# A change to a kernel

A Trainium2 kernel in raw Bass. Each change is traced through the code before it is run; then its result is given, and at the end why.

## The inputs

From the reference program:

~~~python
D_MODEL = 1024
BATCH = 1
SEQ = 1024
DEPTH = 1
BRANCH_WIDTH = D_MODEL // 2
N_BRANCHES = 3
GM_CHUNK = 128
GM_GROUPS = 8
GM_GROUP_DIM = BRANCH_WIDTH // GM_GROUPS
DN_HEADS = 4
DN_HEAD_DIM = BRANCH_WIDTH // DN_HEADS
DN_CHUNK = 64
CONV_WIDTH = 4
SB_HEADS = 8
SB_HEAD_DIM = BRANCH_WIDTH // SB_HEADS
SB_BLOCK = 128
D_FF = 4 * D_MODEL
NORM_EPS = 1e-6
PROJ_SIZES = (BRANCH_WIDTH, BRANCH_WIDTH, BRANCH_WIDTH, BRANCH_WIDTH, BRANCH_WIDTH, BRANCH_WIDTH, DN_HEADS, DN_HEADS, BRANCH_WIDTH, BRANCH_WIDTH, BRANCH_WIDTH, N_BRANCHES * D_MODEL)
P_IN = 9 * BRANCH_WIDTH + 2 * DN_HEADS + N_BRANCHES * D_MODEL
kernel_name = "hybrid_gated_gmlp_deltanet_stickbreaking"
_drawn_inputs = setup_inputs
def setup_inputs(seed: int = 0) -> dict:
    key = jax.random.key(seed)
    ks = jax.random.split(key, 16)
    f32 = jnp.float32
    nrm = lambda k, shp: jax.random.normal(k, shp, f32)
    x = nrm(ks[0], (BATCH, SEQ, D_MODEL))
    norm_g = 1.0 + 0.05 * nrm(ks[1], (DEPTH, 4, D_MODEL))
    w_in = nrm(ks[2], (DEPTH, D_MODEL, P_IN)) * D_MODEL ** -0.5
    b_in = 0.01 * nrm(ks[3], (DEPTH, P_IN))
    sgu_ln_g = 1.0 + 0.05 * nrm(ks[4], (DEPTH, BRANCH_WIDTH))
    sgu_ln_b = 0.01 * nrm(ks[5], (DEPTH, BRANCH_WIDTH))
    w_spatial = nrm(ks[6], (DEPTH, GM_GROUPS, GM_CHUNK, GM_CHUNK)) * GM_CHUNK ** -0.5
    b_spatial = 1.0 + 0.05 * nrm(ks[7], (DEPTH, GM_GROUPS, GM_CHUNK))
    conv_w = nrm(ks[8], (DEPTH, CONV_WIDTH, 3 * BRANCH_WIDTH)) * CONV_WIDTH ** -0.5
    a_log = jnp.log(jax.random.uniform(ks[9], (DEPTH, DN_HEADS), f32, 1.0, 16.0))
    dt = jnp.exp(jax.random.uniform(ks[10], (DEPTH, DN_HEADS), f32, float(np.log(1e-3)), float(np.log(1e-1))))
    dt_bias = dt + jnp.log(-jnp.expm1(-dt))
    dn_norm_g = 1.0 + 0.05 * nrm(ks[11], (DEPTH, DN_HEAD_DIM))
    w_branch = nrm(ks[12], (DEPTH, N_BRANCHES, BRANCH_WIDTH, D_MODEL)) * BRANCH_WIDTH ** -0.5
    w_out = nrm(ks[13], (DEPTH, D_MODEL, D_MODEL)) * D_MODEL ** -0.5
    w_ff1 = nrm(ks[14], (DEPTH, D_MODEL, D_FF)) * D_MODEL ** -0.5
    w_ff2 = nrm(ks[15], (DEPTH, D_FF, D_MODEL)) * D_FF ** -0.5
    return {"x": x, "norm_g": norm_g, "w_in": w_in, "b_in": b_in,
            "sgu_ln_g": sgu_ln_g, "sgu_ln_b": sgu_ln_b, "w_spatial": w_spatial, "b_spatial": b_spatial,
            "conv_w": conv_w, "a_log": a_log, "dt_bias": dt_bias, "dn_norm_g": dn_norm_g,
            "w_branch": w_branch, "w_out": w_out, "w_ff1": w_ff1, "w_ff2": w_ff2}
def setup_inputs(seed=0):
    import zlib
    import numpy as np
    out = dict(_drawn_inputs(seed))
    spreads = {}
    factors = {'b_in': 4.605, 'sgu_ln_g': 4.056, 'sgu_ln_b': 8.0, 'b_spatial': 2.834, 'dn_norm_g': 2.815}
    for name, (base, spread) in spreads.items():
        noise = np.random.default_rng([zlib.crc32(name.encode()), seed]).standard_normal(out[name].shape)
        drawn = base * np.exp(spread * noise) if base else spread * noise
        out[name] = jnp.asarray(drawn.astype(out[name].dtype))
    for name, factor in factors.items():
        out[name] = (out[name] * factor).astype(out[name].dtype)
    return out
~~~

## The kernel

This version passes the check below. Parts that the changes do not touch are left out, as marked.

~~~python
import concourse.bass as bass
from concourse import mybir
from contextlib import ExitStack
import numpy as np
P = 128
D = 1024
S = 1024
KT = D // P
HALF = 512
BW = 512
EPS = 1e-6
NCH = S // P
# ... lines 13 to 18 left out
PAIR_FF = 40
# ... lines 20 to 23 left out
ROW_GATE01 = 28
# ... lines 25 to 31 stand in the diff
V_BIN = V_NORM + 32
# ... lines 33 to 42 left out
def hybrid_decoder_layer(nc, xT, w_stream, w_bd, w_spT, cols_in, consts_in, outT):
# ... lines 44 to 47 left out
    yT = nc.dram_tensor("branch_outputs", (12, P, S), f32, kind="Internal").ap()
    x1T = nc.dram_tensor("residual", (KT, P, S), f32, kind="Internal").ap()
    top = ExitStack()
    scope = [top]
    def sb(name, shape, dt=f32):
        return scope[0].enter_context(nc.sbuf_tensor(name, shape, dt))
    def sem(name):
        return top.enter_context(nc.semaphore(name))
# ... lines 56 to 62 stand in the diff
        w_hi = [sb(f"w_hi{s}", [P, KT, P], f32r) for s in range(2)]
        w_lo = [sb(f"w_lo{s}", [P, KT, P], f32r) for s in range(2)]
        act_hi = sb("act_hi", [P, KT, S], f32r)
        act_lo = sb("act_lo", [P, KT, S], f32r)
# ... lines 67 to 74 left out
        scope[0] = ExitStack()
# ... lines 76 to 84 stand in the diff
            bd = sb("bd", [P, NCH, 8])
# ... lines 86 to 106 left out
        d_X, d_B, d_r = d_gB, d_bB, d_eg
        d_o = d_cv[2]
        scope[0] = ExitStack()
        with scope[0]:
# ... lines 111 to 119 left out
            a_from = sb("a_from", [P, P], f32r)
            a_ones = sb("a_ones", [P, P], f32r)
# ... lines 122 to 127 left out
        with scope[0]:
            g_w = sb("g_w", [P, 8, P])
            g_v = sb("g_v", [P, 4, S])
            g_u = sb("g_u", [P, 4, S])
            g_sq = [sb(f"g_sq{s}", [P, HALF]) for s in range(2)]
# ... lines 133 to 139 left out
        with scope[0]:
            y_hi = sb("y_hi", [P, 12, S], f32r)
            y_lo = sb("y_lo", [P, 12, S], f32r)
# ... lines 143 to 145 left out
        outer = ExitStack()
# ... lines 147 to 165 stand in the diff
        g_bank = [bank("gemm0"), bank("gemm1")]
        z_bank = [bank("z0"), bank("z1")]
        c_bank = bank("cumsum")
# ... lines 169 to 174 stand in the diff
        lo_ready = [sem(f"lo_ready{s}") for s in range(2)]
        blk_done = [sem(f"blk_done{s}") for s in range(2)]
        half_ready = sem("half_ready")
        bank_read = [sem(f"bank_read{s}") for s in range(2)]
        stored = [sem(f"stored{s}") for s in range(2)]
# ... lines 180 to 188 stand in the diff
        use = [sem(f"use{s}") for s in range(2)]
        small = sem("small")
        bd_mm, wbd_zero, bdT_ready = sem("bd_mm"), sem("wbd_zero"), sem("bdT_ready")
        w_sq, w_added = sem("w_sq"), sem("w_added")
# ... lines 193 to 207 left out
        pad_zero = sem("pad_zero")
# ... lines 209 to 223 stand in the diff
            eng.sem_inc(apart, 1)
# ... lines 225 to 230 stand in the diff
            sp.dma_start(w_raw[s][:], w_stream[n, s]).then_inc(raw_loaded[s], 16)
        def split_hi(act, n, s, first=False):
# ... lines 233 to 235 left out
            nc.scalar.activation(w_hi[s][:], w_raw[s][:].rearrange("p (k c) -> p k c", k=KT), ACT.Copy).then_inc(hi_ready[s], 1)
        def split_lo(dve, n, s):
            dve.wait_ge(hi_ready[s], n + 1)
            nc.vector.tensor_tensor(w_lo[s][:], w_raw[s][:].rearrange("p (k c) -> p k c", k=KT),
                                    w_hi[s][:].bitcast(f32), ALU.subtract).then_inc(lo_ready[s], 1)
# ... lines 241 to 249 left out
        def product_half(pe, n, s, hf, a_hi, a_lo, fills, ready=None):
            pe.wait_ge(bank_read[hf], 1 + fills)
            for k in range(KT):
                if ready is not None and hf == 0:
                    pe.wait_ge(*ready(k))
                product_step(pe, n, s, hf, k, a_hi, a_lo)
# ... lines 256 to 280 left out
        def pe_block(pe, n, s, a_hi, a_lo, extra):
            for hf in range(2):
                product_half(pe, n, s, hf, a_hi, a_lo, 2 * n + s + extra)
        MIX_BRANCH = 12
# ... lines 285 to 296 left out
        def pe_beside(pe, b):
            for step in b.steps():
# ... lines 299 to 301 left out
                if k == 0:
                    pe.wait_ge(bank_read[hf], 1 + 2 * n + s)
# ... lines 304 to 315 left out
        def dve_beside(dve, b):
            for step in b.steps():
# ... lines 318 to 362 stand in the diff
                nc.scalar.activation(out[:, HALF * hf:HALF * hf + HALF], d_bank[hf][:], ACT.Ln, scale=scale, bias=eps).then_inc(ln_ready, 1)
            act.wait_ge(ln_ready, 2 * i + 2)
            nc.scalar.activation(out[:], out[:], ACT.Exp, scale=-0.5).then_inc(rstd_ready, 1)
# ... lines 366 to 386 left out
        DN_FUNCS = (ACT.Identity, ACT.Identity, ACT.Gelu)
# ... lines 388 to 393 stand in the diff
            for r in range(4):
                sp.dma_start(x_sb[:, 2 * r:2 * r + 2, :], xT[2 * r:2 * r + 2].rearrange("k p s -> p k s")).then_inc(x_in[r], 16)
            sp.dma_start(cols[:], cols_in).then_inc(loaded, 16)
            sp.dma_start(consts[:], consts_in).then_inc(loaded, 16)
            sp.dma_start(wbd[:], w_bd).then_inc(loaded, 16)
# ... lines 399 to 440 left out
            for r in range(2):
                sp.dma_start(g_v[:, 2 * r:2 * r + 2, :], pT[ROW_V[r]:ROW_V[r] + 2].rearrange("k p s -> p k s")).then_inc(g_load, 16)
# ... lines 443 to 445 left out
            for b in range(8):
                sp_block(sp, PAIR_SG + b // 2, b % 2)
                if b >= 4:
                    sp.wait_ge(g_out, b - 3)
                    sp.dma_start(yT[b - 4], g_y[b % 2][:]).then_inc(g_store[b % 2], 16)
            for s in range(2):
                sp.wait_ge(g_store[s], 32)
# ... lines 453 to 460 stand in the diff
                    load_weights(sp, n + 1, s)
                    for r in range(4):
# ... lines 463 to 465 left out
                        sp.wait_ge(bank_read[hf], 1 + 2 * PAIR_BR + 12 * i + 2 * q + dd)
                        sp.dma_start(gate[r % 2][:], pT[row, :, HALF * hf:HALF * hf + HALF]).then_inc(gate_ld[r % 2], 16)
            end_phase(sp, 5)
            with sp.Fori(0, 4) as i:
                for s in range(2):
# ... lines 471 to 480 stand in the diff
            with sp.Fori(PAIR_FF, N_PAIRS - 1) as n:
# ... lines 482 to 506 stand in the diff
            act.wait_ge(small, 3)
# ... lines 508 to 512 left out
            for h in range(4):
                last = nc.scalar.activation(bt[3][:, h, :], cols[:, V_ALOG + h:V_ALOG + h + 1].broadcast_to([P, NCH]), ACT.Exp)
            last.then_inc(small, 1)
            act_block(act, N_SB - 1, 0, ACT.Identity)
            act.wait_ge(small, 12)
# ... lines 518 to 524 stand in the diff
            with act.Fori(0, 4) as i:
                b = Beside(PAIR_AT + 2 * i, AT_SLOTS, (ACT.Identity,) * 2)
                act_beside(act, b)
                for hf in range(2):
                    act.wait_ge(at_vt, 2 * i + hf + 1)
                    src = z_bank[hf][:].rearrange("p (n c) -> p n c", c=P)
# ... lines 531 to 535 left out
                def copy_z(x):
# ... lines 537 to 539 left out
                    nc.scalar.activation(a_z[x % 4][:, cols_of(x)], z_bank[x % 2][:, cols_of(x)], ACT.Copy, scale=0.125).then_inc(z_read, 1)
# ... lines 541 to 647 left out
            for b in range(4):
                for hf in range(2):
# ... lines 650 to 653 left out
                    nc.scalar.activation(g_sq[x % 2][:], g_v[:, b, HALF * hf:HALF * hf + HALF], ACT.Square).then_inc(g_act, 1)
                    act_beside(act, b8)
            act.wait_ge(g_pe, 10)
            for hf in range(2):
                nc.scalar.activation(g_rstd[:, HALF * hf:HALF * hf + HALF], d_bank[hf][:], ACT.Ln, scale=1.0 / BW, bias=eps).then_inc(g_chain, 1)
# ... lines 659 to 661 left out
            for b in range(4):
                for hf in range(2):
                    act.wait_ge(g_pe, 10 + 4 * b + hf + 1)
                    if b:
                        act.wait_ge(g_pe, 10 + 4 * b)
                    nc.scalar.activation(g_vt[:, 4 * hf:4 * hf + 4, :], z_bank[hf][:].rearrange("p (n c) -> p n c", c=P), ACT.Copy).then_inc(g_act, 1)
                act_beside(act, b8)
# ... lines 669 to 675 stand in the diff
                    n, s = PAIR_BR + 3 * i + q // 2, q % 2
# ... lines 677 to 681 left out
                    if q % 3 == 2:
                        for dd in range(2):
# ... lines 684 to 686 left out
                            nc.scalar.activation(tile_of(act_hi, d), m_acc[:, dd, :], ACT.Copy).then_inc(mh_ready, 1)
            end_phase(act, 5)
            exp_ln_tables()
            with act.Fori(0, 4) as i:
                for s in range(2):
                    n = PAIR_OUT + i
                    for hf in range(2):
                        wait_half(act, n, s, hf, 2 * n + s + HALF_BRANCH)
                        settle(act)
                        nc.scalar.activation(tile_of(mixed, 2 * i + s)[:, HALF * hf:HALF * hf + HALF], g_bank[hf][:], ACT.Copy).then_inc(bank_read[hf], 1)
                    split_hi(act, n + 1, s)
                    act.wait_ge(w_added, 2 * i + s + 1)
                    for hf in range(2):
                        act.wait_ge(bank_read[hf], 1 + 2 * n + s + 1 + MIX_BRANCH)
# ... lines 701 to 711 stand in the diff
                settle(act)
                nc.scalar.activation(tile_of(f_hi, blk)[:, HALF * hf:HALF * hf + HALF], f_t[hf][:], ACT.Copy).then_inc(f_hr, 1)
            def ff_group(g, last=False):
                with act.Fori(0, 4) as i:
                    for s in range(2):
                        n = PAIR_FF + 8 * g + i
                        for hf in range(2):
                            c = 16 * g + 4 * i + 2 * s + hf
                            wait_half(act, n, s, hf, 2 * n + s + HALF_BRANCH)
                            act.wait_ge(f_lr, 1 + 16 * g + 4 * i + 2 * s)
# ... lines 722 to 742 stand in the diff
                    pe_block(pe, i, s, act_hi, act_lo, 0)
            pe.wait_ge(small, 2)
            for hf in range(2):
                t = slice(HALF * hf, HALF * hf + HALF)
                for k in range(KT):
                    nc.tensor.matmul(z_bank[hf][:], wbd_parts[:, k, :], act_hi[:, k, t], start=(k == 0), stop=False)
                    last = nc.tensor.matmul(z_bank[hf][:], wbd_parts[:, k, :], act_lo[:, k, t], start=False, stop=(k == KT - 1))
# ... lines 750 to 753 left out
            for n in range(NCH):
                for part in range(2):
                    last = nc.tensor.matmul(c_bank[:, 8 * n:8 * n + 8], bdT[:, P * n:P * n + P], ident[0:16, 8 * part:8 * part + 8],
                                            start=(part == 0), stop=(part == 1))
            last.then_inc(bd_mm, 1)
            pe_block(pe, N_SB - 1, 0, act_hi, act_lo, 0)
# ... lines 760 to 766 stand in the diff
                pe_beside(pe, b)
                pe.wait_ge(at_loaded, 64 * i + 64)
                for hf in range(2):
                    for n in range(4):
                        last = nc.tensor.transpose(z_bank[hf][:, P * n:P * n + P], a_vT[:, P * (4 * hf + n):P * (4 * hf + n) + P], ident)
# ... lines 772 to 808 left out
                for x in range(NST + LAG):
# ... lines 810 to 812 left out
                    if 1 <= x < NST + 1:
# ... lines 814 to 820 stand in the diff
                    pe_beside(pe, b)
# ... lines 822 to 825 left out
                for j, sq in enumerate((d_eg, d_dt)):
# ... lines 827 to 833 stand in the diff
                    for g in range(2):
# ... lines 835 to 869 left out
                for n in range(NCH):
# ... lines 871 to 875 left out
                    nc.tensor.matmul(d_bank[0][:, 0:P], d_TT[:, n, :], d_vb[:, n, :], start=True, stop=False)
                    nc.tensor.matmul(d_bank[0][:, 0:P], d_wt[:, n, :], d_S[:], start=False, stop=True).then_inc(dn_scan_mm, 1)
# ... lines 878 to 880 left out
                    nc.tensor.matmul(d_bank[0][:, P:2 * P], d_kt[:, n, :], d_vn[:], start=True, stop=True).then_inc(dn_scan_mm, 1)
                    beside()
# ... lines 883 to 905 stand in the diff
            for b in range(4):
                pe.wait_ge(g_chain, 13 + 4 * b + 2)
                for hf in range(2):
# ... lines 909 to 913 left out
                    last.then_inc(g_pe, 1)
                pe_beside(pe, b8)
                pe.wait_ge(g_act, 8 + 2 * b + 2)
                for hf in range(2):
                    if b:
                        pe.wait_ge(g_out, b)
                    for m in range(4):
                        for e in range(2):
                            last = nc.tensor.matmul(d_bank[hf][64 * e:64 * e + 64, P * m:P * m + P],
# ... lines 923 to 955 stand in the diff
                    for s in range(2):
# ... lines 957 to 967 stand in the diff
            dve.wait_ge(small, 1)
            nc.vector.tensor_tensor(wbd_parts[:, :, 8:16], wbd[:], wbd_parts[:, :, 0:8].bitcast(f32), ALU.subtract).then_inc(small, 1)
            dve.wait_ge(rstd_ready, 1)
            normalised(dve, 0, x_sb, V_NORM, rstd0, hbuf)
# ... lines 972 to 980 left out
            nc.vector.tensor_tensor(bd[:], c_bank[:, 0:64].rearrange("p (n c) -> p n c", c=8),
                                    cols[:, None, V_BBD:V_BBD + 8].broadcast_to([P, NCH, 8]), ALU.add).then_inc(small, 1)
# ... lines 983 to 1177 left out
            with dve.Fori(0, 2) as i:
                for q in range(6):
                    n, s = PAIR_BR + 3 * i + q // 2, q % 2
                    for r in range(4):
                        dd, hf = divmod(r, 2)
                        acc = m_acc[:, dd, HALF * hf:HALF * hf + HALF]
# ... lines 1184 to 1190 left out
                        added = 16 * i + 8 * (q // 3) + 4 * (q % 3 - 1) + r
                        if first:
                            dve.wait_ge(ml_ready, 1 + 4 * i + 2 * (q // 3))
                        else:
                            dve.wait_ge(m_added, added)
                        nc.vector.tensor_tensor(acc if first else m_t[:], g_bank[hf][:], gate[hf][:], ALU.mult).then_inc(bank_read[hf], 1)
                        if not first:
                            dve.wait_ge(bank_read[hf], 1 + 2 * PAIR_BR + uses + 1)
                            nc.vector.tensor_tensor(acc, acc, m_t[:], ALU.add).then_inc(m_added, 1)
                    split_lo(dve, n + 1, s)
                    if q % 3 == 2:
                        for dd in range(2):
                            d = 4 * i + 2 * (q // 3) + dd
# ... lines 1204 to 1224 stand in the diff
            def ff_group(g, first=False, last=False):
                with dve.Fori(0, 4) as i:
                    for s in range(2):
                        n = PAIR_FF + 8 * g + i
                        for hf in range(2):
                            c = 16 * g + 4 * i + 2 * s + hf
                            t = slice(HALF * hf, HALF * hf + HALF)
                            dve.wait_ge(bank_read[hf], 1 + 2 * n + s + 1 + MIX_BRANCH)
                            nc.vector.tensor_tensor(f_t[hf][:], f_t[hf][:], f_t[hf][:], ALU.mult).then_inc(f_sqr, 1)
                            dve.wait_ge(f_hr, c + 1)
                            nc.vector.tensor_tensor(tile_of(f_lo, 2 * i + s)[:, t], f_t[hf][:], tile_of(f_hi, 2 * i + s)[:, t].bitcast(f32),
                                                    ALU.subtract).then_inc(f_lr, 1)
                        split_lo(dve, n + 1, s)
                def add_pair(i, split):
                    for s in range(2):
                        n = PAIR_FF + 8 * g + 4 + i
                        for hf in range(2):
                            acc = tile_of(mixed, 2 * i + s)[:, HALF * hf:HALF * hf + HALF]
                            wait_half(dve, n, s, hf, 2 * n + s + HALF_BRANCH)
                            if first:
                                nc.vector.tensor_copy(acc, g_bank[hf][:]).then_inc(bank_read[hf], 1)
                            else:
# ... lines 1247 to 1252 stand in the diff
                    add_pair(3, False)
            ff_group(0, first=True)
            with dve.Fori(1, 3) as g:
# ... lines 1256 to 1271 stand in the diff
            with pool.Fori(0, 4) as i:
                for x in range(NST + 2):
                    if x >= 2 and is_diag(STEPS[x - 2][0], STEPS[x - 2][2]):
# ... lines 1275 to 1277 left out
                        nc.gpsimd.tensor_tensor(a_A[u][:, j, c:c + P], a_A[u][:, j, c:c + P], up_strict, ALU.mult).then_inc(a_masked, 1)
                    if 1 <= x < NST and not group_of(x - 1)[2]:
# ... lines 1280 to 1283 left out
                        nc.gpsimd.tensor_tensor(a_R_lo[(x - 1) % 2][:, c:HALF], a_R[(x - 1) % 2][:, c:HALF],
                                                a_R_hi[(x - 1) % 2][:, c:HALF].bitcast(f32), ALU.subtract).then_inc(r_ready, 1)
                    if x < NST and not group_of(x)[2]:
# ... lines 1287 to 1295 left out
                        else:
# ... lines 1297 to 1299 left out
                            nc.gpsimd.tensor_tensor(a_R[x % 2][:, c:HALF], a_R[(x - 1) % 2][:, c:HALF], a_sp[x % 3][:, c:HALF], ALU.add).then_inc(r_sum, 1)
            end_phase(pool, 2)
# ... lines 1302 to 1309 stand in the diff
    from concourse.bass_utils import run_bass_kernel_spmd as run
    f = lambda a: np.asarray(a)
# ... lines 1312 to 1333 left out
    def on_all(a):
        return np.broadcast_to(a.reshape(1, -1), (P, a.size))
    bsp = np.repeat(f(b_spatial)[0].reshape(4, 2, P), 64, axis=1)
    cw = f(conv_w)[0].reshape(4, 12, P).transpose(2, 1, 0).reshape(P, 48)
    cols = np.concatenate([
        by_partition(f(norm_g)[0]), np.stack([b_in[c:c + P] for c in starts], 1),
        by_partition(f(sgu_ln_g)[0]), by_partition(f(sgu_ln_b)[0]), cw, by_partition(f(dn_norm_g)[0]),
        on_all(f(a_log)[0]), on_all(f(dt_bias)[0]), on_all(b_in[COL_BETA:COL_BETA + 8]),
# ... lines 1342 to 1348 stand in the diff
        "w_bd": np.ascontiguousarray(w_in[:, COL_BETA:COL_BETA + 8].reshape(KT, P, 8).transpose(1, 0, 2)),
        "w_spT": np.ascontiguousarray(f(w_spatial)[0].transpose(2, 0, 1)),
        "cols_in": np.ascontiguousarray(cols),
        "consts_in": consts,
# ... lines 1353 to 1361 left out
~~~

## The check

Each version is built for the chip and then run in the instruction-level simulator with its race detector on. The run must end, and the outputs must be finite and agree with the reference within bounds. A version can fail by a data race, a semaphore race, a deadlock, NaN or inf, wrong values, a read of memory that it has not written, or a refusal by the build. The simulator fills memory that was never written with NaN and refuses most reads of bytes that still belong to an earlier tile.

## Change 1, to the kernel above

~~~diff
--- before.py
+++ after.py
@@ -25,7 +25,7 @@
 ROW_GATE2 = 52
 COL_AU, COL_AV, COL_DQ, COL_BETA, COL_SQ = 0, 512, 1024, 3072, 3080
 COL_GATE = 4616
-C_ID, C_ONE, C_UPI, C_UPS, C_LOI, C_LEV = 0, 1, 2, 3, 4, 5
+C_ID, C_UPI, C_UPS, C_LOI, C_LEV = 0, 1, 2, 3, 4
 N_LEV = 7
 N_CONST = C_LEV + N_LEV
 V_NORM = 0
@@ -56,7 +56,8 @@
     with top:
         consts = sb("consts", [P, N_CONST, P])
         cols = sb("cols", [P, N_COLS])
-        ident, ones = consts[:, C_ID, :], consts[:, C_ONE, :]
+        ident = consts[:, C_ID, :]
+        ones = sb("ones", [P, P])
         eps = cols[:, V_EPS:V_EPS + 1]
         up_incl, up_strict, lo_incl = consts[:, C_UPI, :], consts[:, C_UPS, :], consts[:, C_LOI, :]
         w_raw = [sb(f"w_raw{s}", [P, KT * P]) for s in range(2)]
@@ -76,9 +77,8 @@
         with scope[0]:
             x_sb = sb("x_sb", [P, KT, S])
             sq0 = [sb(f"sq0_{s}", [P, S]) for s in range(3)]
-            ss0 = sb("ss0", [P, S])
             rstd0 = sb("rstd0", [P, S])
-            hbuf = [sb(f"hbuf{s}", [P, S]) for s in range(2)]
+            hbuf = [sb(f"hbuf{s}", [P, S]) for s in range(4)]
             wbd = sb("wbd", [P, KT, 8])
             wbd_parts = sb("wbd_parts", [P, KT, P], f32r)
             bdT = sb("bdT", [16, S])
@@ -147,19 +147,20 @@
         with outer:
             scope[0] = outer
             mixed = sb("mixed", [P, KT, S])
+            sum_sq = sb("sum_sq", [P, S])
             scope[0] = ExitStack()
             with scope[0]:
                 n_sq = [sb(f"n_sq{s}", [P, S]) for s in range(3)]
-                n_ss = sb("n_ss", [P, S])
                 n_rstd = sb("n_rstd", [P, S])
                 n_x = [sb(f"n_x{s}", [P, S]) for s in range(2)]
-                n_h = [sb(f"n_h{s}", [P, S]) for s in range(2)]
+                n_h = [sb(f"n_h{s}", [P, S]) for s in range(4)]
                 x_fin = sb("x_fin", [P, KT, S])
             scope[0] = ExitStack()
             with scope[0]:
                 f_hi = sb("f_hi", [P, KT, S], f32r)
                 f_lo = sb("f_lo", [P, KT, S], f32r)
                 f_t = [sb(f"f_t{s}", [P, HALF]) for s in range(2)]
+                f_sq = [sb(f"f_sq{s}", [P, HALF]) for s in range(2)]
         scope[0] = top
         def bank(name):
             return top.enter_context(nc.psum_tensor(name, [P, HALF], f32))
@@ -169,6 +170,7 @@
         o_bank = bank("attn_out")
         d_bank = [bank("dn0"), bank("dn1")]
         cum_bank = [c_bank, d_bank[0]]
+        ones_set = sem("ones_set")
         loaded = sem("loaded")
         raw_loaded = [sem(f"raw_loaded{s}") for s in range(2)]
         hi_ready = [sem(f"hi_ready{s}") for s in range(2)]
@@ -180,9 +182,10 @@
         staged = [sem(f"staged{s}") for s in range(2)]
         apart = sem("apart")
         phase = sem("phase")
-        sq_ready, sq_added, ss_ready = sem("sq_ready"), sem("sq_added"), sem("ss_ready")
+        sq_ready, sq_used, ss_ready = sem("sq_ready"), sem("sq_used"), sem("ss_ready")
         ln_ready, rstd_ready = sem("ln_ready"), sem("rstd_ready")
-        h_ready, hh_ready, hl_ready = sem("h_ready"), sem("hh_ready"), sem("hl_ready")
+        h_ready, hh_ready = sem("h_ready"), sem("hh_ready")
+        hl_ready = [sem(f"hl_ready{q}") for q in ("_even", "_odd")]
         x_in = [sem(f"x_in{r}") for r in range(4)]
         gw_load, gu_load = sem("gw_load"), sem("gu_load")
         ld = [sem(f"ld{s}") for s in range(2)]
@@ -209,15 +212,17 @@
         g_load, g_chain, g_pe, g_act = sem("g_load"), sem("g_chain"), sem("g_pe"), sem("g_act")
         g_masked = sem("g_masked")
         g_out, g_store = sem("g_out"), [sem(f"g_store{s}") for s in range(2)]
-        y_ld = [sem(f"y_ld{b}") for b in range(3)]
+        y_ld = [sem(f"y_ld{r}") for r in range(6)]
         yh_ready, yl_ready = sem("yh_ready"), sem("yl_ready")
         gate_ld = [sem(f"gate_ld{s}") for s in range(2)]
         gate_sig = [sem(f"gate_sig{s}") for s in range(2)]
         m_added, mh_ready, ml_ready = sem("m_added"), sem("mh_ready"), sem("ml_ready")
-        x_ld, x_used, x1_ready, x1_st = sem("x_ld"), sem("x_used"), sem("x1_ready"), sem("x1_st")
+        x_ld, x1_st = [sem(f"x_ld{r}") for r in range(4)], sem("x1_st")
+        x1_ready = [sem(f"x1_ready{q}") for q in ("_even", "_odd")]
         n_chain = sem("n_chain")
         f_relu, f_sqr, f_hr, f_lr, f_acc = sem("f_relu"), sem("f_sqr"), sem("f_hr"), sem("f_lr"), sem("f_acc")
-        out_ready, out_st = sem("out_ready"), sem("out_st")
+        out_st = sem("out_st")
+        out_ready = [sem(f"out_ready{q}") for q in ("_even", "_odd")]
         def tile_of(t, k):
             return t[:, ds(k, 1), :].rearrange("p k s -> p (k s)")
         def settle(eng):
@@ -225,6 +230,8 @@
         def end_phase(eng, k):
             eng.drain().then_inc(phase, 1)
             eng.wait_ge(phase, 5 * k)
+        def leave_phase(pe):
+            pe.drain().then_inc(phase, 1)
         def load_weights(sp, n, s, first=False):
             if not first:
                 sp.wait_ge(lo_ready[s], n)
@@ -318,45 +325,41 @@
                 blk, r = divmod(step, 16)
                 if r == 15:
                     split_lo(dve, b.n0 + blk // 2 + 1, blk % 2)
-        def norm_squares(act, i, src, buf, ready=None):
+        def norm_squares(act, i, src, buf, ready):
             for k in range(KT):
-                if ready is not None:
-                    act.wait_ge(*ready(k))
+                act.wait_ge(*ready(k))
                 if k >= 3:
-                    act.wait_ge(sq_added, 7 * max(0, i - 1) + k - 2)
+                    act.wait_ge(sq_used, 4 * i + k - 2)
                 elif i:
                     act.wait_ge(ss_ready, i)
                 nc.scalar.activation(buf[k % 3][:], src(k), ACT.Square).then_inc(sq_ready, 1)
-        def norm_add(dve, i, buf, acc):
-            for k in range(1, KT):
-                dve.wait_ge(sq_ready, 8 * max(0, i - 1) + k + 1)
-                if k > 1:
-                    dve.wait_ge(sq_added, 7 * max(0, i - 1) + k - 1)
-                elif i:
-                    dve.wait_ge(ss_ready, i)
-                nc.vector.tensor_tensor(acc[:], buf[0][:] if k == 1 else acc[:], buf[k % 3][:], ALU.add).then_inc(sq_added, 1)
-        def normalised(dve, i, src, gain, rstd, buf):
-            base = KT * min(i, 1)
-            for k in range(KT + 1):
-                if k < KT:
-                    if k >= 2:
-                        dve.wait_ge(hh_ready, base + k - 1)
-                        dve.wait_ge(hl_ready, base + k - 1)
-                    nc.vector.scalar_tensor_tensor(buf[k % 2][:], src[:, k, :], cols[:, gain + k:gain + k + 1], rstd[:],
-                                                   ALU.mult, ALU.mult).then_inc(h_ready, 1)
-                if k:
-                    dve.wait_ge(hh_ready, base + k)
-                    nc.vector.tensor_tensor(act_lo[:, k - 1, :], buf[(k - 1) % 2][:], act_hi[:, k - 1, :].bitcast(f32), ALU.subtract).then_inc(hl_ready, 1)
-        def norm_sums(pe, i, acc):
-            if i == 1:
-                pe.wait_ge(w_added, 10)
-            else:
-                pe.wait_ge(sq_added, 7 * max(0, i - 1) + 7)
+        def norm_products(pe, i, buf):
             for hf in range(2):
                 if i:
                     pe.wait_ge(ln_ready, 2 * i)
-                last = nc.tensor.matmul(d_bank[hf][:], ones, acc[:, HALF * hf:HALF * hf + HALF], start=True, stop=True)
+            for k in range(KT):
+                pe.wait_ge(sq_ready, 4 * i + k + 1)
+                for hf in range(2):
+                    last = nc.tensor.matmul(d_bank[hf][:], ones[:], buf[k % 3][:, HALF * hf:HALF * hf + HALF], start=(k == 0), stop=(k == KT - 1))
+                last.then_inc(sq_used if k < KT - 1 else ss_ready, 1)
+        def loop_sums(pe, i, added):
+            pe.wait_ge(w_added, added)
+            pe.wait_ge(ln_ready, 2 * i)
+            for hf in range(2):
+                last = nc.tensor.matmul(d_bank[hf][:], ones[:], sum_sq[:, HALF * hf:HALF * hf + HALF], start=True, stop=True)
             last.then_inc(ss_ready, 1)
+        def lower_part(ve, i, k, buf):
+            ve.wait_ge(hh_ready, KT * min(i, 1) + k + 1)
+            ve.tensor_tensor(act_lo[:, k, :], buf[k % 4][:], act_hi[:, k, :].bitcast(f32), ALU.subtract).then_inc(hl_ready[k % 2], 1)
+        def normalised(dve, i, src, gain, rstd, buf):
+            for k in range(KT + 1):
+                if k < KT:
+                    if k >= 4:
+                        dve.wait_ge(hl_ready[k % 2], 4 * min(i, 1) + k // 2 - 1)
+                    nc.vector.scalar_tensor_tensor(buf[k % 4][:], src[:, k, :], cols[:, gain + k:gain + k + 1], rstd[:],
+                                                   ALU.mult, ALU.mult).then_inc(h_ready, 1)
+                if k % 2:
+                    lower_part(nc.vector, i, k - 1, buf)
         def norm_root(act, i, out, scale=1.0 / D):
             act.wait_ge(ss_ready, i + 1)
             for hf in range(2):
@@ -388,6 +391,14 @@
         DN_SLOTS = [8.0] * 4 + [5.0] * 2 + [1.6] * 12 + [0.35] * (2 * NDS - 12) + [1.5] * (2 * NCH) + [4.0] * 2
         SG_SLOTS = [16, 12] + [3] * 8 + [8] + [8.5] * 8
         AT_SLOTS = [1.5] + [1] * (NST + LAG)
+        def add_residual(ve, k):
+            ve.wait_ge(n_chain, k + 1)
+            ve.wait_ge(ld[k % 2], 16 * (k // 2 + 1))
+            ve.tensor_tensor(mixed[:, k, :], mixed[:, k, :], n_x[k % 2][:], ALU.add).then_inc(x1_ready[k % 2], 1)
+        def add_output(ve, k):
+            ve.wait_ge(n_chain, KT + k + 1)
+            ve.wait_ge(x_ld[k // 2], 16)
+            ve.tensor_tensor(x_fin[:, k, :], x_fin[:, k, :], mixed[:, k, :], ALU.add).then_inc(out_ready[k % 2], 1)
         block = top.enter_context(nc.Block())
         @block.sync
         def _(sp):
@@ -453,8 +464,8 @@
             for s in range(2):
                 sp.wait_ge(stored[s], 1 + 16 * PAIR_BR)
             end_phase(sp, 4)
-            for b in range(3):
-                sp.dma_start(y_lo[:, 4 * b:4 * b + 4, :].bitcast(f32), yT[4 * b:4 * b + 4].rearrange("k p s -> p k s")).then_inc(y_ld[b], 16)
+            for r in range(6):
+                sp.dma_start(y_lo[:, 2 * r:2 * r + 2, :].bitcast(f32), yT[2 * r:2 * r + 2].rearrange("k p s -> p k s")).then_inc(y_ld[r], 16)
             with sp.Fori(0, 2) as i:
                 for q in range(6):
                     n, s = PAIR_BR + 3 * i + q // 2, q % 2
@@ -471,10 +482,10 @@
                     load_weights(sp, PAIR_OUT + i + 1, s)
             for k in range(KT):
                 if k >= 2:
-                    sp.wait_ge(x1_ready, k - 1)
+                    sp.wait_ge(x1_ready[k % 2], k // 2)
                 sp.dma_start(n_x[k % 2][:], xT[k]).then_inc(ld[k % 2], 16)
             for k in range(KT):
-                sp.wait_ge(x1_ready, k + 1)
+                sp.wait_ge(x1_ready[k % 2], k // 2 + 1)
                 sp.dma_start(x1T[k], mixed[:, k, :]).then_inc(x1_st, 16)
             sp.wait_ge(x1_st, 16 * KT)
             end_phase(sp, 6)
@@ -482,25 +493,26 @@
                 for s in range(2):
                     load_weights(sp, n + 1, s)
             end_phase(sp, 7)
-            sp.dma_start(x_fin[:], x1T.rearrange("k p s -> p k s")).then_inc(x_ld, 16)
+            for r in range(4):
+                sp.dma_start(x_fin[:, 2 * r:2 * r + 2, :], x1T[2 * r:2 * r + 2].rearrange("k p s -> p k s")).then_inc(x_ld[r], 16)
             for k in range(KT):
-                sp.wait_ge(out_ready, k + 1)
+                sp.wait_ge(out_ready[k % 2], k // 2 + 1)
                 sp.dma_start(outT[k], x_fin[:, k, :]).then_inc(out_st, 16)
             sp.wait_ge(out_st, 16 * KT)
         @block.scalar
         def _(act):
             exp_ln_tables()
             norm_squares(act, 0, lambda k: x_sb[:, k, :], sq0, ready=lambda k: (x_in[k // 2], 16))
+            norm_root(act, 0, rstd0)
             for s in range(2):
                 split_hi(act, 0, s, first=True)
             act.wait_ge(loaded, 48)
             nc.scalar.activation(wbd_parts[:], ident[:, None, :].broadcast_to([P, KT, P]), ACT.Copy, scale=0.0).then_inc(wbd_zero, 1)
             act.wait_ge(wbd_zero, 1)
             nc.scalar.activation(wbd_parts[:, :, 0:8], wbd[:], ACT.Copy).then_inc(small, 1)
-            norm_root(act, 0, rstd0)
             for k in range(KT):
                 act.wait_ge(h_ready, k + 1)
-                nc.scalar.activation(act_hi[:, k, :], hbuf[k % 2][:], ACT.Copy).then_inc(hh_ready, 1)
+                nc.scalar.activation(act_hi[:, k, :], hbuf[k % 4][:], ACT.Copy).then_inc(hh_ready, 1)
             with act.Fori(0, N_SB - 1) as i:
                 for s in range(2):
                     act_block(act, i, s, ACT.Identity)
@@ -518,7 +530,7 @@
             nc.scalar.activation(bt[4][:], bd_gc[:], ACT.Exp).then_inc(small, 1)
             act_block(act, N_SB - 1, 1, ACT.Identity)
             end_phase(act, 1)
-            for tri, c in ((a_from, lo_incl), (a_ones, ones)):
+            for tri, c in ((a_from, lo_incl), (a_ones, ones[:])):
                 last = nc.scalar.activation(tri[:], c, ACT.Copy)
             last.then_inc(tri_ready, 1)
             exp_ln_tables()
@@ -669,7 +681,7 @@
                 act_beside(act, b8)
             end_phase(act, 4)
             for k in range(12):
-                act.wait_ge(y_ld[k // 4], 16)
+                act.wait_ge(y_ld[k // 2], 16)
                 nc.scalar.activation(y_hi[:, k, :], y_lo[:, k, :].bitcast(f32), ACT.Copy).then_inc(yh_ready, 1)
             with act.Fori(0, 2) as i:
                 for q in range(6):
@@ -701,11 +713,11 @@
                     settle(act)
                     nc.scalar.activation(n_sq[s][:], tile_of(mixed, 2 * i + s), ACT.Square).then_inc(w_sq, 1)
             norm_root(act, 1, n_rstd)
-            norm_squares(act, 2, lambda k: mixed[:, k, :], n_sq, ready=lambda k: (x1_ready, k + 1))
+            norm_squares(act, 2, lambda k: mixed[:, k, :], n_sq, ready=lambda k: (x1_ready[k % 2], k // 2 + 1))
             norm_root(act, 2, n_rstd)
             for k in range(KT):
                 act.wait_ge(h_ready, KT + k + 1)
-                nc.scalar.activation(act_hi[:, k, :], n_h[k % 2][:], ACT.Copy).then_inc(hh_ready, 1)
+                nc.scalar.activation(act_hi[:, k, :], n_h[k % 4][:], ACT.Copy).then_inc(hh_ready, 1)
             end_phase(act, 6)
             def ff_hi(blk, hf, count):
                 act.wait_ge(f_sqr, count)
@@ -722,21 +734,32 @@
                             nc.scalar.activation(f_t[hf][:], g_bank[hf][:], ACT.Relu).then_inc(bank_read[hf], 1)
                             ff_hi(2 * i + s, hf, c + 1)
                         split_hi(act, n + 1, s)
+                def sum_squares(i, s):
+                    for hf in range(2):
+                        act.wait_ge(bank_read[hf], 1 + 2 * (PAIR_FF + 8 * g + 4 + i) + s + 1 + MIX_BRANCH)
+                        act.wait_ge(w_added, 10 + 4 * i + 2 * s + hf)
+                        settle(act)
+                        nc.scalar.activation(f_sq[hf][:], tile_of(mixed, 2 * i + s)[:, HALF * hf:HALF * hf + HALF], ACT.Square).then_inc(w_sq, 1)
                 with act.Fori(0, 3 if last else 4) as i:
                     for s in range(2):
                         split_hi(act, PAIR_FF + 8 * g + 4 + i + 1, s)
+                        if last:
+                            sum_squares(i, s)
+                if last:
+                    for s in range(2):
+                        sum_squares(3, s)
             with act.Fori(0, 3) as g:
                 ff_group(g)
             ff_group(3, last=True)
             end_phase(act, 7)
-            norm_squares(act, 3, lambda k: mixed[:, k, :], n_sq)
             norm_root(act, 3, n_rstd)
         @block.tensor
         def _(pe):
+            pe.wait_ge(ones_set, 1)
+            norm_products(pe, 0, sq0)
             pe.wait_ge(loaded, 48)
-            norm_sums(pe, 0, ss0)
             for hf in range(2):
-                product_half(pe, 0, 0, hf, act_hi, act_lo, 0, ready=lambda k: (hl_ready, k + 1))
+                product_half(pe, 0, 0, hf, act_hi, act_lo, 0, ready=lambda k: (hl_ready[k % 2], k // 2 + 1))
             pe_block(pe, 0, 1, act_hi, act_lo, 0)
             with pe.Fori(1, N_SB - 2) as i:
                 for s in range(2):
@@ -760,7 +783,7 @@
             pe.wait_ge(small, 11)
             nc.tensor.matmul(z_bank[1][:, 0:32], up_incl, bd_g[:].rearrange("p h n -> p (h n)"), start=True, stop=True).then_inc(bd_mm, 1)
             pe_block(pe, N_SB - 1, 1, act_hi, act_lo, 0)
-            end_phase(pe, 1)
+            leave_phase(pe)
             pe.wait_ge(tri_ready, 1)
             with pe.Fori(0, 4) as i:
                 b = Beside(PAIR_AT + 2 * i, AT_SLOTS, (ACT.Identity,) * 2)
@@ -814,7 +837,7 @@
                         sums_above(x - 1)
                     if x >= 3 and group_of(x - 3)[2]:
                         weighted_values(x - 3)
-            end_phase(pe, 2)
+            leave_phase(pe)
             with pe.Fori(0, 4) as i:
                 b = Beside(PAIR_DN + 3 * i, DN_SLOTS, DN_FUNCS)
                 def beside():
@@ -827,7 +850,7 @@
                     pe.wait_ge(dn_sq, 3 * i + j + 1)
                     for g in range(2):
                         pe.wait_ge(dn_taken[g], 1 + DN_USES * i + j)
-                        nc.tensor.matmul(d_bank[g][:], ones, sq[:].rearrange("p n c -> p (n c)")[:, HALF * g:HALF * g + HALF],
+                        nc.tensor.matmul(d_bank[g][:], ones[:], sq[:].rearrange("p n c -> p (n c)")[:, HALF * g:HALF * g + HALF],
                                          start=True, stop=True).then_inc(dn_prod[g], 1)
                     beside()
                 for x, name in enumerate(DN_STAGES):
@@ -883,23 +906,23 @@
                 pe.wait_ge(dn_sq, 3 * i + 3)
                 pe.wait_ge(dn_scan_ev, 17 * i + 17)
                 for g in range(2):
-                    nc.tensor.matmul(d_bank[g][:], ones, d_X[:].rearrange("p n c -> p (n c)")[:, HALF * g:HALF * g + HALF],
+                    nc.tensor.matmul(d_bank[g][:], ones[:], d_X[:].rearrange("p n c -> p (n c)")[:, HALF * g:HALF * g + HALF],
                                      start=True, stop=True).then_inc(dn_prod[g], 1)
                     beside()
-            end_phase(pe, 3)
+            leave_phase(pe)
             b8 = Beside(PAIR_SG, SG_SLOTS, (ACT.Identity,) * 4)
             pe_beside(pe, b8)
             pe.wait_ge(g_load, 32)
             for hf in range(2):
                 for b in range(4):
-                    last = nc.tensor.matmul(d_bank[hf][:], ones, g_v[:, b, HALF * hf:HALF * hf + HALF], start=(b == 0), stop=(b == 3))
+                    last = nc.tensor.matmul(d_bank[hf][:], ones[:], g_v[:, b, HALF * hf:HALF * hf + HALF], start=(b == 0), stop=(b == 3))
                 last.then_inc(g_pe, 1)
             pe_beside(pe, b8)
             pe.wait_ge(g_chain, 2)
             for b in range(4):
                 for hf in range(2):
                     pe.wait_ge(g_act, 2 * b + hf + 1)
-                    nc.tensor.matmul(d_bank[hf][:], ones, g_sq[hf][:], start=(b == 0), stop=(b == 3)).then_inc(g_pe, 1)
+                    nc.tensor.matmul(d_bank[hf][:], ones[:], g_sq[hf][:], start=(b == 0), stop=(b == 3)).then_inc(g_pe, 1)
                     pe_beside(pe, b8)
             pe_beside(pe, b8)
             pe.wait_ge(g_masked, 1)
@@ -923,33 +946,39 @@
                                                     g_vt[:, 4 * hf + m, 64 * e:64 * e + 64], g_w[:, 2 * b + e, :], start=True, stop=True)
                     last.then_inc(g_pe, 1)
                 pe_beside(pe, b8)
-            end_phase(pe, 4)
+            leave_phase(pe)
             with pe.Fori(0, 2) as i:
                 for q in range(6):
                     n, s = PAIR_BR + 3 * i + q // 2, q % 2
                     pe.wait_ge(lo_ready[s], n + 1)
-                    pe.wait_ge(yl_ready, 4 * (q % 3) + 4)
                     for r in range(4):
                         dd, hf = divmod(r, 2)
                         t = slice(HALF * hf, HALF * hf + HALF)
                         pe.wait_ge(bank_read[hf], 1 + 2 * PAIR_BR + 12 * i + 2 * q + dd)
                         for k in range(4):
                             kk, y = 4 * dd + k, 4 * (q % 3) + k
+                            if r == 0:
+                                pe.wait_ge(yl_ready, y + 1)
                             nc.tensor.matmul(g_bank[hf][:], w_hi[s][:, kk, :], y_hi[:, y, t], start=(k == 0), stop=False)
                             nc.tensor.matmul(g_bank[hf][:], w_hi[s][:, kk, :], y_lo[:, y, t], start=False, stop=False)
                             last = nc.tensor.matmul(g_bank[hf][:], w_lo[s][:, kk, :], y_hi[:, y, t], start=False, stop=(k == 3))
                         last.then_inc(half_ready if r < 3 else blk_done[s], 1)
-            end_phase(pe, 5)
+            leave_phase(pe)
+            pe.wait_ge(ml_ready, 1 + KT)
+            settle(pe)
             with pe.Fori(0, 4) as i:
                 for s in range(2):
                     pe_block(pe, PAIR_OUT + i, s, act_hi, act_lo, MIX_BRANCH)
-            norm_sums(pe, 1, n_ss)
-            norm_sums(pe, 2, n_ss)
-            end_phase(pe, 6)
+            loop_sums(pe, 1, 10)
+            norm_products(pe, 2, n_sq)
+            leave_phase(pe)
             def ff_group(g):
                 with pe.Fori(0, 4) as i:
                     for s in range(2):
-                        pe_block(pe, PAIR_FF + 8 * g + i, s, act_hi, act_lo, MIX_BRANCH)
+                        n = PAIR_FF + 8 * g + i
+                        for hf in range(2):
+                            product_half(pe, n, s, hf, act_hi, act_lo, 2 * n + s + MIX_BRANCH,
+                                         ready=(lambda k: (hl_ready[k % 2], 4 + k // 2 + 1)) if s == 0 else None)
                 pe.wait_ge(f_lr, 1 + 16 * g + 16)
                 settle(pe)
                 with pe.Fori(0, 4) as i:
@@ -957,11 +986,10 @@
                         pe_block(pe, PAIR_FF + 8 * g + 4 + i, s, f_hi, f_lo, MIX_BRANCH)
             with pe.Fori(0, 4) as g:
                 ff_group(g)
-            end_phase(pe, 7)
-            norm_sums(pe, 3, n_ss)
+            leave_phase(pe)
+            loop_sums(pe, 3, 11 + 16)
         @block.vector
         def _(dve):
-            norm_add(dve, 0, sq0, ss0)
             for s in range(2):
                 split_lo(dve, 0, s)
             dve.wait_ge(loaded, 48)
@@ -1204,21 +1232,19 @@
                             dve.wait_ge(mh_ready, d + 1)
                             nc.vector.tensor_tensor(tile_of(act_lo, d), m_acc[:, dd, :], tile_of(act_hi, d).bitcast(f32), ALU.subtract).then_inc(ml_ready, 1)
             end_phase(dve, 5)
-            nc.vector.memset(n_ss[:], 0.0).then_inc(w_added, 1)
+            nc.vector.memset(sum_sq[:], 0.0).then_inc(w_added, 1)
             with dve.Fori(0, 4) as i:
                 for s in range(2):
                     split_lo(dve, PAIR_OUT + i + 1, s)
                     dve.wait_ge(w_sq, 2 * i + s + 1)
                     dve.wait_ge(w_added, 2 * i + s + 2)
-                    nc.vector.tensor_tensor(n_ss[:], n_ss[:], n_sq[s][:], ALU.add).then_inc(w_added, 1)
+                    nc.vector.tensor_tensor(sum_sq[:], sum_sq[:], n_sq[s][:], ALU.add).then_inc(w_added, 1)
             dve.wait_ge(rstd_ready, 2)
             for k in range(KT):
                 nc.vector.scalar_tensor_tensor(mixed[:, k, :], mixed[:, k, :], cols[:, V_NORM + 8 + k:V_NORM + 9 + k], n_rstd[:],
                                                ALU.mult, ALU.mult).then_inc(n_chain, 1)
-                dve.wait_ge(n_chain, k + 1)
-                dve.wait_ge(ld[k % 2], 16 * (k // 2 + 1))
-                nc.vector.tensor_tensor(mixed[:, k, :], mixed[:, k, :], n_x[k % 2][:], ALU.add).then_inc(x1_ready, 1)
-            norm_add(dve, 2, n_sq, n_ss)
+                if k % 2 == 0:
+                    add_residual(nc.vector, k)
             dve.wait_ge(rstd_ready, 3)
             normalised(dve, 2, mixed, V_NORM + 16, n_rstd, n_h)
             end_phase(dve, 6)
@@ -1247,6 +1273,14 @@
                                 nc.vector.tensor_tensor(acc, acc, g_bank[hf][:], ALU.add).then_inc(bank_read[hf], 1)
                         if split:
                             split_lo(dve, n + 1, s)
+                        if last:
+                            for hf in range(2):
+                                c, t = 4 * i + 2 * s + hf, slice(HALF * hf, HALF * hf + HALF)
+                                dve.wait_ge(w_sq, 8 + c + 1)
+                                dve.wait_ge(w_added, 11 + c)
+                                nc.vector.tensor_tensor(sum_sq[:, t], sum_sq[:, t], f_sq[hf][:], ALU.add).then_inc(w_added, 1)
+                if last:
+                    nc.vector.memset(sum_sq[:], 0.0).then_inc(w_added, 1)
                 with dve.Fori(0, 3 if last else 4) as i:
                     add_pair(i, True)
                 if last:
@@ -1256,16 +1290,17 @@
                 ff_group(g)
             ff_group(3, last=True)
             end_phase(dve, 7)
-            norm_add(dve, 3, n_sq, n_ss)
             dve.wait_ge(rstd_ready, 4)
             for k in range(KT):
                 nc.vector.scalar_tensor_tensor(mixed[:, k, :], mixed[:, k, :], cols[:, V_NORM + 24 + k:V_NORM + 25 + k], n_rstd[:],
                                                ALU.mult, ALU.mult).then_inc(n_chain, 1)
-                dve.wait_ge(n_chain, KT + k + 1)
-                dve.wait_ge(x_ld, 16)
-                nc.vector.tensor_tensor(x_fin[:, k, :], x_fin[:, k, :], mixed[:, k, :], ALU.add).then_inc(out_ready, 1)
+                if k % 2 == 0:
+                    add_output(nc.vector, k)
         @block.gpsimd
         def _(pool):
+            nc.gpsimd.memset(ones[:], 1.0).then_inc(ones_set, 1)
+            for k in range(1, KT, 2):
+                lower_part(nc.gpsimd, 0, k, hbuf)
             end_phase(pool, 1)
             nc.gpsimd.memset(a_k[:], 0.0).then_inc(pad_zero, 1)
             nc.gpsimd.memset(a_v[:], 0.0).then_inc(pad_zero, 1)
@@ -1302,8 +1337,16 @@
             end_phase(pool, 3)
             pool.wait_ge(gw_load, 16)
             nc.gpsimd.tensor_tensor(g_w[:], g_w[:], up_incl[:, None, :].broadcast_to([P, 8, P]), ALU.mult).then_inc(g_masked, 1)
-            for k in range(4, 8):
-                end_phase(pool, k)
+            end_phase(pool, 4)
+            end_phase(pool, 5)
+            for k in range(1, KT, 2):
+                add_residual(nc.gpsimd, k)
+            for k in range(1, KT, 2):
+                lower_part(nc.gpsimd, 2, k, n_h)
+            end_phase(pool, 6)
+            end_phase(pool, 7)
+            for k in range(1, KT, 2):
+                add_output(nc.gpsimd, k)
 def kernel(x, norm_g, w_in, b_in, sgu_ln_g, sgu_ln_b, w_spatial, b_spatial, conv_w, a_log, dt_bias, dn_norm_g,
            w_branch, w_out, w_ff1, w_ff2):
     import concourse.bacc as bacc
@@ -1342,7 +1385,7 @@
         bsp.transpose(1, 0, 2).reshape(P, 4 * P), np.full((P, 1), EPS, np.float32)], axis=1)
     p, c = np.arange(P)[:, None], np.arange(P)[None, :]
     levels = [(c >> (v + 1) == p >> (v + 1)) & ((c >> v) % 2 == 1) & ((p >> v) % 2 == 0) for v in range(N_LEV)]
-    consts = np.stack([p == c, p >= 0 * c, p <= c, p < c, p >= c, *levels], axis=1).astype(np.float32)
+    consts = np.stack([p == c, p <= c, p < c, p >= c, *levels], axis=1).astype(np.float32)
     arrays = {
         "xT": np.ascontiguousarray(x[0].T.reshape(KT, P, S)),
         "w_stream": w_stream,
~~~

### Trace

1. Hunks in order.
- Constants: `C_ONE` goes and `ones` becomes its own SBUF tensor. Host `np.stack` changes to match.
- Phase 1 buffers: `ss0` goes, `hbuf` becomes four.
- Last scopes: `sum_sq` joins `mixed`, `n_ss` goes, `n_h` becomes four, `f_sq` is new.
- Semaphores: `ones_set`, `sq_used`, pairs `hl_ready`, `x1_ready`, `out_ready`, six `y_ld`, four `x_ld`.
- `leave_phase` for PE: it increments `phase` and does not wait.
- Norm helpers: DVE adds are replaced by accumulating products into `d_bank`; `lower_part`, `add_residual` and `add_output` are shared between DVE and Pool.
- SP: split loads and parity waits.
- ACT: `norm_root(act, 0, rstd0)` moves up; `sum_squares` is new.
- PE: reordered waits. DVE: `sum_sq`. Pool: memset of `ones` and the odd tiles.

2. Constants. The stack is now `p == c, p <= c, p < c, p >= c, *levels`, indices 0, 1, 2, 3, 4.., equal to `C_ID, C_UPI, C_UPS, C_LOI, C_LEV`; 11 planes match `N_CONST`. `ones` is written by `nc.gpsimd.memset(ones[:], 1.0).then_inc(ones_set, 1)`. PE waits `ones_set` 1 before its first product, and ACT's `a_ones` copy comes after `end_phase(act, 1)`, which Pool joins.

3. Space. The mixed scope with norm buffers takes 32+4+12+4+8+16+32 = 108 KiB; with ff buffers 32+4+64+4+4 = 108 KiB. The branch scope already holds `y_hi` and `y_lo` (96 KiB), plus `m_acc`, `m_t` and the gates, about 14 KiB by their uses. Growth stays under that peak, so no new limit appears.

4. Does `leave_phase` let PE count twice for one barrier? PE's second increment needs work that others do only after their barrier: `tri_ready` in phase 2, `dn_sq` in phase 3, `g_load` in phase 4, `yl_ready` in phase 5, repeated `bank_read` in phases 6 and 7. So 5k is met by one increment from each engine. Early PSUM writes go to `g_bank`, held by `bank_read`; `d_bank` in phase 4 is behind `pe.wait_ge(g_load, 32)`. The drain before the increment protects what PE was reading. Some opening lines of phase 3 are left out and are not judged.

5. First norm on ACT and PE. `norm_squares(act, 0, ...)`: k=0,1,2 wait only `x_in[k//2]`; k=3 waits `sq_used` 1; k=7 waits 5. PE product k waits `sq_ready` k+1 and increments `sq_used` for k=0..6, then `ss_ready` to 1. Buffer k%3 is free when product k-3 is done, value k-2. This part moves without a cycle. The two accumulation groups are in different banks, so `start` in one cannot clear the other.

6. Then `norm_root(act, 0, rstd0)`. It waits `ss_ready` 1 and issues `nc.scalar.activation(..., d_bank[hf][:], ACT.Ln, scale=scale, bias=eps)`. Here `eps = cols[:, V_EPS:V_EPS + 1]`, an SBUF operand inside `cols`. Who writes it? `sp.dma_start(cols[:], cols_in).then_inc(loaded, 16)`. Who orders that write before this read? In the earlier version `act.wait_ge(loaded, 48)` stood above `norm_root`. Now it stands below, after the two `split_hi` calls.

7. Can another chain supply the order? ACT has waited `x_in[0..3]`, which are the x loads only, plus `sq_used` and `ss_ready`. PE on the path to `ss_ready` has waited `ones_set` and `sq_ready`; its `pe.wait_ge(loaded, 48)` now follows `norm_products(pe, 0, sq0)`, where it formerly preceded `norm_sums`. Pool waits for nothing before the memset. DVE's `loaded` wait feeds neither. So both routes through `loaded` were removed together.

8. Does queue order help, since the x loads precede `cols` on SP? `cols` is issued after them, so finished x loads say nothing about it; and by the Trainium skill's DMA page, DMAs through the same engine are unordered and only the full completion count shows that data landed. The body of `exp_ln_tables()` is left out; it takes no engine handle, and nothing printed shows a wait in it. The read of `cols` at `V_EPS` is therefore concurrent with the DMA write. In time the small `cols` load probably lands before eight squares and products end, so the value may well be right, while the detector still sees an unordered pair.

9. Second norm. `sq_used` ends the first at 7. For i=2, k=3 waits 8+1 = 9, which is product k=1, fed by `sq_ready` 10, already produced. k=7 waits 13, product k=5. The base is off by one on the strict side, with no cycle. For k<3, `ss_ready` 2 follows all reads of `n_sq`.

10. `normalised` with four buffers: k=4 waits `hl_ready[0]` 1, given by DVE's `lower_part` of 0 issued at k=1; k=5 waits `hl_ready[1]` 1 from Pool; k=7 waits 2. Each lower part follows `hh_ready`, so ACT's read of the buffer is covered as well. PE's waits k//2+1, and 4 more later, match. Pool operands are all in SBUF.

11. Residual: Pool's odd k waits `n_chain` k+1 and `ld[1]`. SP at k=2 waits `x1_ready[0]` 1, at k=7 `x1_ready[1]` 3. ACT overwrites `n_rstd` only after `x1_ready[1]` 4, thus after `n_chain` 8. Output counts have the same form.

12. `w_added`: the first DVE add waits 2 after one memset, so a priming increment exists in a line left out. The value is 10 after eight adds, 11 after the second memset, 27 after sixteen more. `loop_sums(pe, 3, 11 + 16)` agrees. ACT's wait 10+c frees `f_sq[hf]` after add c-2, which leaves 10+c. PE's phase 6 start waits `ml_ready` 9, the last count.

13. `y_ld[k // 2]` covers 12 tiles with six loads. PE's `yl_ready` y+1 at r=0 serves r=1..3 of the same q.

14. Weighing. The counts and barriers close; the moved `norm_root` does not. ACT's `Ln` bias read from `cols` has no ordering with the `cols` load on any schedule, and it comes in the first phase. A read of unwritten bytes is possible only if that load is late, so it ranks below. The forecast is a data race on `cols`.

Verdict before the run: it fails with a data race (chance of passing: 6 in 100).

### Result

The version failed with a data race.

~~~text
RaceCondition: Single-core race (core 0)
READ(cols) without proper synchronization with prior op WRITE(cols) that updates loaded to 16, but this READ only waited on loaded >= 0. The prior op is SDMA packets on HWDGE queue of SP (qSPDynamicHW) engines 0,1,2,3,4,5,6,7,8,9,10,11,12,13,14,15 (#4 on engine 0).
Prior Instruction I-56 :  SP DMACopy out=[dt.float32@cols_set:[[678, 128], [1, 678]]] in=[dt.float32@cols_in_set:[[678, 128], [1, 678]]] queue=qSPDynamicHW mode=Copy oob_is_err=True cce_op=AluOpType.bypass single_packet=False ant_dge_precooked=True  update:S[loaded]+=16
Current Instruction I-857 : ACT Activation wait:S[ss_ready]>=1 out=[dt.float32@rstd0_set:[[1024, 128], [1, 512]]] in=[dt.float32@dn0_set:[[512, 128], [1, 512]], dt.float32@cols_set+677:[[678, 128], [1, 1]], 0.0009765625, 0] func=ActivationFunctionType.Ln  update:S[ln_ready]++1
~~~

## Trying a fix

Steps 6 to 8 found this. I-56 is the `cols` load that raises `loaded` by 16; I-857 is the ACT `Ln` that waits `ss_ready`>=1 and reads `cols_set+677`, the `eps` bias. A repair can put ACT's `loaded` 48 wait above `norm_root(act, 0, rstd0)`, keeping PE's early products.

~~~diff
--- before.py
+++ after.py
@@ -504,8 +504,8 @@
             exp_ln_tables()
             norm_squares(act, 0, lambda k: x_sb[:, k, :], sq0, ready=lambda k: (x_in[k // 2], 16))
+            act.wait_ge(loaded, 48)
             norm_root(act, 0, rstd0)
             for s in range(2):
                 split_hi(act, 0, s, first=True)
-            act.wait_ge(loaded, 48)
             nc.scalar.activation(wbd_parts[:], ident[:, None, :].broadcast_to([P, KT, P]), ACT.Copy, scale=0.0).then_inc(wbd_zero, 1)
             act.wait_ge(wbd_zero, 1)
~~~

All three loads on `loaded` add 16, so 48 proves that `cols` has landed before either `Ln`. SP issues them without needing ACT's later work, so no cycle appears, and the moved wait still precedes the reads of `ident` and `wbd`. No space or count changes. The remaining risk is a second fault in the Pool split, the PE departures or the final sums that the first-phase race hid; their printed counts close. Chance of passing: 86 in 100.

The patched version passed the check.

The run confirms that the patched version has no race on `cols` and that the second-norm, Pool and barrier changes pass with it (the patched version was not run on a chip). The patch cures the fault. It gives up the freedom of the first `Ln` pair and the two `split_hi` calls to start before all three loads land. PE's wait, put back before `norm_products(pe, 0, sq0)`, would also order the read, but would hold back the products.

## Why change 1 failed

The deciding rule is from the DMA page of the Trainium skill: only the full completion count shows that a DMA's data has landed, and issue order on a queue does not replace that wait. In the passing kernel two waits on `loaded` protected the read: ACT's own `act.wait_ge(loaded, 48)` above `norm_root`, and PE's before `norm_sums(pe, 0, ss0)`. A chip could take a stale epsilon if the load were late. Nothing printed excludes it.

The trace in hindsight. Steps 6 to 8 decided it, and they hold: the bias operand, the moved ACT wait and the moved PE wait. Recounted and confirmed: `sq_used` waits of 9 and 13, `w_added` 10, 11 and 27, and both 108 KiB totals. The result settles the doubt about `exp_ln_tables()`: it supplies no wait on `loaded`. The priming increment of `w_added` in step 12 and the sizes of `m_acc`, `m_t` and the gates in step 3 rested on left-out lines; the pass of the patched version supports both. "probably lands" in step 8 was a guess that no run tests. No second fault showed.

To carry over. When a call is moved above a wait on the same engine, list every operand of its instructions, a small bias column included, and find for each DMA-loaded one a remaining wait for the full count, on this engine or on one whose later signal it waits for. Check also whether the other engine's wait that used to carry the order has moved.
